# A change to a kernel

A Trainium2 kernel in raw Bass. Each change is traced through the code before it is run; then its result is given, and at the end why.

## The inputs

From the reference program:

~~~python
D_MODEL = 1024
BATCH = 1
SEQ = 512
DEPTH = 2
GRID_W = 64
Q_BLOCK = 128
NORM_EPS = 1e-6
ROPE_THETA = 10000.0
HY_D = 256
HY_ORDER = 2
HY_EMB = 33
HY_BANDS = (HY_EMB - 1) // 2
HY_FILTER_HIDDEN = 64
HY_DECAY_TARGET = 1e-2
HY_FAST_DECAY_PCT = 0.3
HY_SLOW_DECAY_PCT = 1.5
GQA_HEADS = 8
GQA_KV_HEADS = 2
GQA_HEAD_DIM = 64
MLA_HEADS = 4
MLA_Q_RANK = 256
MLA_KV_RANK = 128
MLA_NOPE_DIM = 64
MLA_ROPE_DIM = 32
MLA_V_DIM = 64
D_MIX = HY_D + GQA_HEADS * GQA_HEAD_DIM + MLA_HEADS * MLA_V_DIM
D_FF = 2816
IN_SPLITS = ((HY_ORDER + 1) * HY_D, GQA_HEADS * GQA_HEAD_DIM, GQA_KV_HEADS * GQA_HEAD_DIM,
             GQA_KV_HEADS * GQA_HEAD_DIM, MLA_Q_RANK, MLA_KV_RANK, MLA_ROPE_DIM)
D_IN = 1952
kernel_name = 'hybrid_hyena_gqa_mla_encoder'
F32 = jnp.float32
~~~

The reference program's inputs, by name, type and shape:

~~~text
x: float32 [1, 512, 1024]
mix_pre_norm: float32 [2, 1024]
w_in: float32 [2, 1024, 1952]
hy_conv_w: float32 [2, 3, 768]
hy_conv_b: float32 [2, 768]
hy_filt_w1: float32 [2, 33, 64]
hy_filt_b1: float32 [2, 64]
hy_filt_freq1: float32 [2, 64]
hy_filt_w2: float32 [2, 64, 64]
hy_filt_b2: float32 [2, 64]
hy_filt_freq2: float32 [2, 64]
hy_filt_w3: float32 [2, 64, 1024]
hy_skip: float32 [2, 2, 256]
gqa_q_norm: float32 [2, 64]
gqa_k_norm: float32 [2, 64]
mla_q_a_norm: float32 [2, 256]
mla_w_uq: float32 [2, 256, 384]
mla_kv_a_norm: float32 [2, 128]
mla_w_ukv: float32 [2, 128, 512]
hy_out_norm: float32 [2, 256]
gqa_out_norm: float32 [2, 512]
mla_out_norm: float32 [2, 256]
w_out: float32 [2, 1024, 1024]
mix_post_norm: float32 [2, 1024]
ffn_pre_norm: float32 [2, 1024]
w_up: float32 [2, 1024, 5632]
ffn_conv_w: float32 [2, 3, 5632]
ffn_conv_b: float32 [2, 5632]
w_down: float32 [2, 2816, 1024]
ffn_post_norm: float32 [2, 1024]
~~~

## The kernel

This version passes the check below. Parts that the changes do not touch are left out, as marked.

~~~python
from contextlib import ExitStack
import concourse.bass as bass
import numpy as np
from concourse import mybir
F32 = mybir.dt.float32
F32R = mybir.dt.float32r
ACT = mybir.ActivationFunctionType
ALU = mybir.AluOpType
AX = mybir.AxisListType
P = 128
DM, T, DEPTH = 1024, 512, 2
DC = DM // P
TC = T // P
# ... lines 14 to 16 left out
GH, GKV, GD = 8, 2, 64
MH, MQR, MKVR, MN, MR, MV = 4, 256, 128, 64, 32, 64
MD = MN + MR
DFF = 2816
FC = DFF // P
D_IN = 3 * HD + GH * GD + 2 * GKV * GD + MQR + MKVR + MR
NF = T // 2
WIN = -(-D_IN // P)
C_Q = 3 * HD // P
C_K = C_Q + GH * GD // P
C_V = C_K + 1
C_MQ = C_V + 1
C_MKV = C_MQ + MQR // P
C_MKR = C_MKV + 1
assert C_MKR == WIN - 1 and D_IN - C_MKR * P == MR
ITEM = 8
I_OUT = WIN
I_UP = I_OUT + DC
I_DOWN = I_UP + 2 * FC
DOWN_PARTS = [(0, FC % ITEM)] + [(k, ITEM) for k in range(FC % ITEM, FC, ITEM)]
ITEMS = I_DOWN + DC * len(DOWN_PARTS)
assert DEPTH == 2 and DEPTH * HHID == P
# ... lines 39 to 49 stand in the diff
    return g + 1
def split(lay, n):
    g = lay * ITEMS + n
    return g + 1 - sum(z <= g for z in FOURTH)
HALF = [slice(0, T // 2), slice(T // 2, T)]
def chunk(q, half, c):
    return 2 * (c + 1) if q == 0 else (2 * q + half) * DC + c + 1
PM = {}
_at = 0
for _name, _n in (("mix_pre", DC), ("hy_w", 18), ("hy_b", 6), ("skip", 4), ("mqa", 2), ("mkva", 1),
# ... lines 60 to 77 left out
def build(nc, a, out):
    ctx = ExitStack()
    with ctx:
# ... lines 81 to 132 left out
        qf = sb("qf", [P, GH // 2, T])
# ... lines 134 to 139 left out
        cq = sb("cq", [P, 2, T])
        with ExitStack() as s:
            zraw = sb("zraw", [P, ITEM * P], F32, s)
        ckv = sb("ckv", [P, T])
# ... lines 144 to 163 left out
        with ExitStack() as s:
            with ExitStack() as s2:
                ckh = sb("ckh", [P, T], F32R, s2)
                ckl = sb("ckl", [P, T], F32R, s2)
                cqh = sb("cqh", [P, 2, T], F32R, s2)
                cql = sb("cql", [P, 2, T], F32R, s2)
                q2 = sb("q2", [P, 2, T], F32R, s2)
                uqr = sb("uqr", [P, 2, MH * MD], F32, s2)
                uqh = sb("uqh", [P, 2, MH * MD], F32R, s2)
                uql = sb("uql", [P, 2, MH * MD], F32R, s2)
                ukr = sb("ukr", [P, T], F32, s2)
                ukh = sb("ukh", [P, T], F32R, s2)
                ukl = sb("ukl", [P, T], F32R, s2)
# ... lines 177 to 183 left out
            q3 = sb("q3", [P, 2, T], F32R, s)
# ... lines 185 to 191 left out
        S = {}
        for name in (
                "ident_in", "fconst_in", "fw2_in", "const_in", "x_in0", "x_in1", "x_in2", "x_in3", "pre_in", "par_in", "w3_in",
                "filt_in", "tab_in", "mla_in", "raw0", "raw1", "z_in", "sw_in0", "sw_in1", "kr_in", "mk_in", "mq_in", "out_sem",
                "raw_ok", "const_ok", "x_tr", "x_first", "fst_tr", "pre_tr", "pre_ok", "par_tr", "par_ok", "f_mm", "f_arg", "f_sin",
                "hi_ready", "lo_ready", "z_hi", "z_lo", "pe_item",
                "x_new", "gh_ready", "gl_ready", "xsq", "xsq_used", "xstat", "rbc_ready",
                "y_half", "x_own", "ysq", "ysq_used", "ycopy", "stat_post", "rms_post", "t_ready",
                "evac", "conv1", "conv_done", "nsq", "nstat", "nstd", "nrm", "nperm", "roped", "vtr", "vcopy", "khi", "klo",
                "fc_mm", "fc_done", "fd_mm", "fd_copy", "fd_done",
# ... lines 202 to 208 stand in the diff
            S[name] = sem(name)
        dve_self = S["dve_self"]
        block = ctx.enter_context(nc.Block())
        def one(w, lay):
            return w[bass.ds(lay, 1)]
        SQ_BANKS = [(2, 6), (1, 6)]
        STAT_BANK = [0, 2]
        LAST_BANK = [(DC - 1, 1), (DC - 1, 3)]
        LAG = 4
# ... lines 218 to 221 left out
        GROUPS = [(uc, 0, 2, 0), (qf, 0, 4, 2), (cq, 0, 2, 6)]
        B7 = [("n", 0), ("n", 1), ("pe", 0), ("k", 0), ("k", 1)] + [("v", i) for i in range(TC)]
        B7_FIRST = {1: 0, 2: 2, 4: 3, 7: 6, 8: 7}
# ... lines 225 to 228 left out
        HEADS = GH + MH
        PAIRS = HEADS // 2
        N_TILES = HEADS * TC
        S_BANK = lambda h, sc: 2 + (h * TC + sc) % 3
        N_BANK = lambda h, qc: (h * TC + qc) % 2
        assert N_TILES % 3 == 0 and N_TILES % 2 == 0
        SCALE = MD ** -0.5
        ROW = lambda h: slice(GD, GD + TC) if h < GH else slice(MD, MD + TC)
        @block.sync
        def _(sp):
# ... lines 239 to 244 left out
            def item(lay, n, src, tiles=ITEM, cols=P):
                slot = n % 2
                used = lay * ITEMS + n - 2
                sp.wait_ge(S["lo_ready"], split(0, used - 2 if used in FOURTH else used) + 2)
                dst = raw[:, slot, :].rearrange("p (c n) -> p c n", n=P)[:, 0:tiles, 0:cols]
                sp.dma_start(dst, src.rearrange("o p c n -> (o p) c n")).then_inc(S[f"raw{slot}"], 16)
# ... lines 251 to 269 left out
            for i, n in enumerate(("hy_filt_b1", "hy_filt_freq1", "hy_filt_b2", "hy_filt_freq2")):
# ... lines 271 to 304 left out
            for dst, src in ((b64, "c_b64"), (rope, "c_rope")):
                sp.dma_start(dst[:], a[src]).then_inc(S["const_in"], 16)
            sp.dma_start(TI[:], a["c_ti"]).then_inc(S["tab_in"], 16)
            for lay in range(DEPTH):
# ... lines 309 to 327 left out
                for c in range(2):
                    sp.dma_start(uqr[:, c, 0:MH * MN].rearrange("p (h n) -> p h n", h=MH), uq[c, :, :, 0:MN]
                                 ).then_inc(S["mla_in"], 16)
                    for half in range(2):
                        at, n0 = MH * (MN + half * MR // 2), MN + half * MR // 2
                        sp.dma_start(uqr[:, c, at:at + MH * MR // 2].rearrange("p (h n) -> p h n", h=MH),
                                     uq[c, :, :, n0:n0 + MR // 2]).then_inc(S["mla_in"], 16)
                uk = a["mla_w_ukv"][lay].rearrange("p (h two n) -> two p h n", h=MH, two=2)
                for two in range(2):
                    sp.dma_start(ukr[:, two * MH * MN:(two + 1) * MH * MN].rearrange("p (h n) -> p h n", h=MH), uk[two]
                                 ).then_inc(S["mla_in"], 16)
                for i in range(2):
                    item(lay, I_OUT + i, w_out[bass.ds(lay, 1), :, :, i * P:(i + 1) * P])
                sp.wait_ge(S["evac"], lay * WIN + WIN)
                for half in range(2):
                    to, src = MN + half * MR // 2, MN + (1 - half) * MR // 2
                    sp.dma_start(krs[to:to + MR // 2, :], kr[src:src + MR // 2, :]).then_inc(S["kr_in"], 16)
                sp.wait_ge(S["q_roped"], lay + 1)
                for hh in range(MH):
                    for half in range(2):
                        to, src = MN + half * MR // 2, (half * MH + hh) * MR // 2
                        sp.dma_start(mqf[to:to + MR // 2, hh, :], qpe[src:src + MR // 2, :]).then_inc(S["mq_in"], 16)
                sp.wait_ge(S["roped"], lay * 6 + 6)
                for hh in range(MH):
# ... lines 352 to 358 stand in the diff
                for i in range(4, DC - 1, 2):
                    for j in range(2):
                        item(lay, I_OUT + i + j, w_out[bass.ds(lay, 1), :, :, bass.ds((i + j) * P, P)])
                for j in range(FC):
                    if j != 1:
                        item(lay, I_UP + 2 * j, w_up[bass.ds(lay, 1), :, :, bass.ds(j * P, P)])
                    item(lay, I_UP + 2 * j + 1, w_up[bass.ds(lay, 1), :, :, bass.ds(DFF + j * P, P)])
                for m in range(0, DC - 1, 2):
                    for j in range(2):
                        for i, (k, n) in enumerate(DOWN_PARTS):
                            item(lay, I_DOWN + (m + j) * 3 + i,
                                 w_down[bass.ds(lay, 1), :, k:k + n, bass.ds((m + j) * P, P)], tiles=n)
                if lay < DEPTH - 1:
                    for i in range(2):
                        item(lay, ITEMS + i, w_in[lay + 1:lay + 2, :, :, i * P:(i + 1) * P])
# ... lines 374 to 381 left out
        def _(pool):
# ... lines 383 to 389 left out
            def lo(g, slot):
                pool.wait_ge(S["hi_ready"], split(0, g))
                h, l = (xh[:], xl[:]) if third(0, g) else (wh[:, slot, :], wl[:, slot, :])
                nc.gpsimd.tensor_tensor(l, raw[:, slot, :], h.bitcast(F32), ALU.subtract).then_inc(S["lo_ready"], 1)
# ... lines 394 to 406 left out
            for lay in range(DEPTH):
                for n in range(2, I_OUT - 1, 2):
                    for slot in range(2):
                        lo(lay * ITEMS + n + slot, slot)
                def q_lo(h):
                    half = h % 2
                    rows, other = slice(half * GD, (half + 1) * GD), slice((1 - half) * GD, (2 - half) * GD)
                    pool.wait_ge(S["q2hi"], lay * GH + h + 1)
                    nc.gpsimd.tensor_tensor(Q2[h % 3][other, :], qf[rows, h // 2, :], Q2[h % 3][rows, :].bitcast(F32),
                                            ALU.subtract).then_inc(S["q2lo"], 1)
                def q_again(h):
                    pool.wait_ge(S["q2hi"], lay * GH + h + 1)
                    if h >= 2:
                        pool.wait_ge(S["s_tile"], lay * N_TILES + (h - 1) * TC)
                    nc.gpsimd.tensor_copy(q3[0:GD, h % 2, :], qf[(h % 2) * GD:(h % 2 + 1) * GD, h // 2, :]
                                          ).then_inc(S["q3"], 1)
                    pool.wait_ge(S["q3"], lay * GH + h + 1)
                pool.wait_ge(S["lo_ready"], split(lay, I_OUT - 1) + 2)
                q_lo(0)
                pool.wait_ge(S["q2lo"], lay * GH + 1)
                q_lo(1)
# ... lines 428 to 433 stand in the diff
                pool.wait_ge(S["lo_ready"], split(lay, I_OUT) + 2)
                for h in range(2, GH):
                    q_again(h)
                    if h + 1 < GH:
                        q_lo(h + 1)
                        pool.wait_ge(S["q2lo"], lay * GH + h + 2)
                    if h == 3:
                        nc.gpsimd.memset(mkf[MD:MD + TC, :, :], 1.0).then_inc(S["m_one"], 1)
                        pool.wait_ge(S["m_one"], lay + 1)
                lo(lay * ITEMS + I_OUT + 1, 1)
                for n in range(I_OUT + 2, I_UP + 1, 2):
                    if n == I_OUT + 6:
                        pool.wait_ge(S["z_hi"], lay + 1)
                        nc.gpsimd.tensor_tensor(zl[:], zraw[:], zh[:].bitcast(F32), ALU.subtract).then_inc(S["z_lo"], 1)
                    for slot in range(2):
                        lo(lay * ITEMS + n + slot, slot)
                add(lay, 0)
                for n in range(I_UP + 2, ITEMS + 1 if lay < DEPTH - 1 else ITEMS - 1, 2):
                    for slot in range(2):
                        if n + slot != I_UP + 2:
                            lo(lay * ITEMS + n + slot, slot)
                add(lay, 1)
        @block.scalar
        def _(act):
            A = nc.scalar.activation
            def hi(lay, n, slot):
                g = lay * ITEMS + n
                act.wait_ge(S[f"raw{slot}"], 16 * (g // 2 + 1 - (0 if slot else sum(z < g for z in FOURTH))))
                act.wait_ge(S["pe_item"], freed(lay, n))
                A(xh[:] if third(lay, n) else wh[:, slot, :], raw[:, slot, :], ACT.Copy).then_inc(S["hi_ready"], 1)
            C = Chain(act, S["act_self"])
            def inverse_root(dst, tmp, src, width, bias=True):
                if bias:
                    C.do(A(tmp, src, ACT.Ln, bias=eps[:, 0:1], scale=1.0 / width))
                else:
                    C.do(A(tmp, src, ACT.Ln))
                C.join()
                return A(dst, tmp, ACT.Exp, scale=-0.5 if bias else -1.0)
# ... lines 472 to 479 left out
            def prep_squares(q, lay, n):
                for c in range(DC):
                    if c == 4:
                        hi(lay, n + 1, (n + 1) % 2)
# ... lines 484 to 495 left out
            def last_square(lay, b, half):
# ... lines 497 to 500 left out
                else:
                    act.wait_ge(S["pe_item"], lay * ITEMS + (I_UP if b == 0 else ITEMS) + 2)
# ... lines 503 to 507 left out
            def new_stream(lay, b, n):
# ... lines 509 to 515 left out
                hi(lay, n, n % 2)
                prep(q, off, 1, range(DC))
                prep_squares(q, lay, n)
                if b == 0:
                    hi(lay, n + 2, n % 2)
# ... lines 521 to 537 left out
            for c in range(2, DC):
                x_copy(c)
                x_scale(c)
                if c == 4:
                    hi(0, 0, 0)
                if c == 6:
                    hi(0, 1, 1)
            sines(0)
            for c in range(DC):
# ... lines 547 to 551 left out
                if c == 3:
                    hi(0, 2, 0)
# ... lines 554 to 558 left out
            hi(0, 3, 1)
# ... lines 560 to 564 left out
            for lay in range(DEPTH):
# ... lines 566 to 573 left out
                def squares(i, src):
# ... lines 575 to 579 left out
                    A(sq[:, k % 2, :], src, ACT.Square).then_inc(S["nsq"], 1)
# ... lines 581 to 591 left out
                def q_hi(h):
                    rows = slice((h % 2) * GD, (h % 2 + 1) * GD)
                    if h >= 3:
                        act.wait_ge(S["s_tile"], lay * N_TILES + TC * (h - 2))
# ... lines 596 to 607 left out
                for t in range(WIN):
                    if t >= 3:
                        hi(lay, t + 1, (t + 1) % 2)
# ... lines 611 to 619 left out
                    if i in (C_MQ, C_MQ + 1):
                        squares(i, cq[:, i - C_MQ, :])
                    if i == C_MKV:
                        squares(i, ckv[:])
# ... lines 624 to 636 left out
                    if t == C_K + 4:
# ... lines 638 to 642 left out
                        for dst, src in ((uqh, uqr), (ukh, ukr)):
                            A(dst[:], src[:], ACT.Copy).then_inc(S["mhi"], 1)
                act.wait_ge(S["h_done"], lay * 2 + 2)
                act.wait_ge(S["nrm"], lay * 7 + 6)
                A(cqh[:], cq[:], ACT.Copy).then_inc(S["mhi"], 1)
                def group_square(k):
                    g = 0 if k < 2 else 1 if k < 6 else 2
                    src, _, _, c0 = GROUPS[g]
                    if k >= 2:
                        act.wait_ge(S["gsq_used"], lay * DC + k - 1)
                    A(sq[:, k % 2, :], src[:, k - c0, :], ACT.Square).then_inc(S["gsq"], 1)
# ... lines 654 to 659 left out
                def group_hi(g):
                    src, _, n, c0 = GROUPS[g]
                    for c in range(n):
                        act.wait_ge(S["y_norm"], lay * DC + c0 + c + 1)
                        A(yh[:, c0 + c, :], src[:, c, :], ACT.Copy).then_inc(S["ygh"], 1)
                def bank7(k):
                    kind, i = B7[k]
                    dst, scale = (mqf, 1.0) if kind == "n" else (mkf, SCALE)
                    act.wait_ge(S["b7_full"], lay * len(B7) + k + 1)
                    A(dst[0:MN, 2 * i, :], ps[0:MN, 7, :], ACT.Copy, scale=scale)
                    A(dst[0:MN, 2 * i + 1, :], ps[MN:2 * MN, 7, :], ACT.Copy, scale=scale).then_inc(S["b7_free"], 1)
                def mla_keys(i):
                    if i == 0:
                        act.wait_ge(S["mk_in"], (lay + 1) * 16 * MH)
                    act.wait_ge(S["b7_free"], lay * len(B7) + 4 + i // 2)
                    act.wait_ge(S["s_tile"], lay * N_TILES + TC * (4 + 4 * (i // 2)))
                    A(KMLA[i][0:MD, :], mkf[0:MD, i, :], ACT.Copy).then_inc(S["m_hi"], 1)
                def mla_queries(i):
                    h = GH + i
                    if i == 0:
                        act.wait_ge(S["mq_in"], (lay + 1) * 16 * 2 * MH)
                    act.wait_ge(S["s_tile"], lay * N_TILES + TC * (h - 2))
                    A(Q2[h % 3][0:MD, :], mqf[0:MD, i, :], ACT.Copy).then_inc(S["m_hi"], 1)
                def exp(h, sc):
                    act.wait_ge(S["s_tile"], lay * N_TILES + h * TC + sc + 1)
                    if h >= 4 and sc == 0:
                        act.wait_ge(S["pv"], lay * PAIRS + (h - 4) // 2 + 1)
                        act.wait_ge(S["summed"], lay * HEADS + h - 3)
# ... lines 688 to 694 left out
                act.wait_ge(S["pe_item"], lay * ITEMS + I_OUT + 2)
                for h in range(HEADS):
                    exp(h, 0)
                    if h == 0:
                        hi(lay, I_OUT + 1, 1)
                    if h + 2 < GH:
                        q_hi(h + 2)
                    elif h + 2 < HEADS:
                        mla_keys(h + 2 - GH)
                    exp(h, 1)
                    if h in B7_FIRST and B7[B7_FIRST[h]][0] in ("n", "k"):
                        bank7(B7_FIRST[h])
# ... lines 707 to 711 left out
                    if h == HEADS - 1:
                        group_root(1)
                    exp(h, 3)
                    if h in B7_SECOND and B7[B7_SECOND[h]][0] in ("n", "k"):
                        bank7(B7_SECOND[h])
                    if GH <= h + 2 < HEADS:
                        mla_queries(h + 2 - GH)
                    if h >= 3 and h % 2:
                        inverse((h - 3) // 2)
                    if h == 1:
                        act.wait_ge(S["nrm"], lay * 7 + 7)
                        A(ckh[:], ckv[:], ACT.Copy).then_inc(S["mhi"], 1)
# ... lines 724 to 731 left out
                    if h == 9:
                        act.wait_ge(S["b7_full"], lay * len(B7) + len(B7))
                        group_hi(0)
                    if h == 10:
                        act.wait_ge(S["y_pair"], lay * PAIRS + 4)
                        group_square(5)
                    if h == 11:
                        group_hi(1)
                        act.wait_ge(S["y_pair"], lay * PAIRS + 5)
                        group_square(6)
# ... lines 742 to 753 stand in the diff
                        A(zh[:], zraw[:], ACT.Copy).then_inc(S["z_hi"], 1)
                hi(lay, I_UP + 1, 1)
                new_stream(lay, 0, I_UP + 3)
                tables("gelu_apprx_tanh_and_others")
                for j in range(FC):
                    r = lay * FC + j
                    def tap(k):
                        act.wait_ge(S["f_evac"], r * 2 + k + 1)
                        A(cv[:, k, :], pad[:, k, 1:T + 1], ACT.Identity,
# ... lines 763 to 765 left out
                    if j == 1:
                        hi(lay, I_UP + 7, 1)
                    elif j:
                        hi(lay, j * 2 + (I_UP + 4), 0)
# ... lines 770 to 772 left out
                    if j == 0:
                        hi(lay, I_UP + 6, 0)
                    elif 1 < j < FC - 1:
                        hi(lay, j * 2 + (I_UP + 5), 1)
# ... lines 777 to 779 left out
                for m in range(DC):
                    for i in range(len(DOWN_PARTS)):
                        n = I_DOWN + 3 * m + i
                        if (m or i) and (m < DC - 1 or i < 2) and (lay < DEPTH - 1 or n + 2 < ITEMS):
                            hi(lay, n + 2, n % 2)
                    if m < DC - 1:
                        act.wait_ge(S["pe_item"], lay * ITEMS + I_DOWN + 3 * m + 2 + 3)
                        ysquare(lay, 1, m)
                if lay < DEPTH - 1:
                    hi(lay, ITEMS + 1, 1)
                    new_stream(lay, 1, ITEMS + 2)
# ... lines 791 to 804 left out
        def _(pe):
# ... lines 806 to 846 left out
            def weights(lay, n):
                if lay * ITEMS + n in FOURTH:
# ... lines 849 to 856 left out
            def item_ready(lay, n):
                if lay * ITEMS + n in FOURTH:
# ... lines 859 to 903 left out
            def first_items(lay, q, n, banks):
                lags = (0, 1, 3)[:len(banks)]
                for at in range(2 * DC + lags[-1]):
                    for i, lag in enumerate(lags):
# ... lines 908 to 920 left out
            for lay in range(DEPTH):
                def item(t):
# ... lines 923 to 925 left out
                    def gate(k):
# ... lines 927 to 930 left out
                        if t == WIN - 1 and k == DC - 1:
                            turn_maxima(0)
# ... lines 933 to 949 left out
                def filt_spec(k):
# ... lines 951 to 956 left out
                    src = hsum if k < 2 else hdif
                    for par_ in range(2):
                        for c in range(2):
                            ins = mm(ps[:, b + par_, :], TF[:, par_, c, k * P:(k + 1) * P], src[:, 2 * par_ + c, :],
# ... lines 961 to 995 left out
                def stat(k, chunks, weights, first_sq):
# ... lines 997 to 1000 left out
                    for n, s_ in enumerate(chunks):
                        ins = mm(ps[:, ROOT_BANK[k], :], weights[:], sq[:, s_, :], start=(n == 0), stop=(n == len(chunks) - 1))
                    ins.then_inc(S["nstat"], 1)
                def peaks(h, tiles_):
                    for qc in tiles_:
                        cols = slice(qc * P, (qc + 1) * P)
                        i = h * TC + qc
                        if i < 2:
                            pe.wait_ge(S["evac"], lay * WIN + WIN - 2)
                        else:
                            pe.wait_ge(S["nmax"], lay * N_TILES + i - 1)
                        if qc == 0 and h < GH:
                            pe.wait_ge(S["q2hi"], lay * GH + h + 1)
                            pe.wait_ge(S["q2lo"], lay * GH + h + 1)
                            if h == 0:
                                pe.wait_ge(S["khi"], lay * 4 + 4)
                        if qc == 0 and h >= GH:
                            pe.wait_ge(S["m_hi"], lay * 2 * MH + 2 * (h - GH) + 2)
                        if h < GH:
                            q, k = Q2[h % 3][:, cols], ka[:, h // 4, :]
                        else:
                            q, k = Q2[h % 3][0:MD, cols], KMLA[h - GH][0:MD, :]
                        mm(ps[:, N_BANK(h, qc), :], q, k, start=True, stop=True).then_inc(S["n_tile"], 1)
                def turn_maxima(h):
                    pe.wait_ge(S["nmax"], lay * N_TILES + (h + 1) * TC)
                    mm(ps[ROW(h), N_BANK(h, TC - 1), 0:P], nm[:, h % 2, :], ident[:], start=True, stop=True).then_inc(S["nm_tr"], 1)
                def scores(h, sc):
                    i = h * TC + sc
                    bank = S_BANK(h, sc)
                    if i >= 3:
                        pe.wait_ge(S["p_ready"], lay * N_TILES + i - 2)
                    elif i == 0:
                        pe.wait_ge(S["nstd"], lay * 7 + 6)
                        pe.wait_ge(S["klo"], lay * 3 + 3)
                    elif i == 1:
# ... lines 1036 to 1040 left out
                    if h < GH:
                        mm(ps[:, bank, :], ka[:, h // 4, keys], Q2[h % 3], start=True, stop=False)
                    if sc == 0:
                        if h < GH:
                            pe.wait_ge(S["q3"], lay * GH + h + 1)
                        elif h == GH:
                            pe.wait_ge(S["m_one"], lay + 1)
                        pe.wait_ge(S["nm_row"], lay * HEADS + h + 1)
                    if h < GH:
                        ins = mm(ps[:, bank, :], kb[row, h // 4, keys], q3[row, h % 2, :], start=False, stop=True)
                    else:
                        ins = mm(ps[:, bank, :], mkf[row, h - GH, keys], mqf[row, h - GH, :], start=True, stop=True)
                    ins.then_inc(S["s_tile"], 1)
# ... lines 1054 to 1103 left out
                def free7(use, i):
# ... lines 1105 to 1109 left out
                    if was == "item":
                        pe.wait_ge(S["b7_free"], lay * len(B7) + n + 1)
                    elif was == "den":
                        pe.wait_ge(S["den_inv"], lay * PAIRS + n + 1)
                    else:
                        pe.wait_ge(S["gstd"], lay * 3 + n + 1)
                def group(g):
                    n = GROUPS[g][2]
                    free7("group", g)
                    pe.wait_ge(S["gsq_used"], lay * DC + GROUPS[g][3] + n)
                    mm(ps[:, 7, :], ones, acc[:], start=True, stop=True).then_inc(S["gstat"], 1)
                def bank7(k):
                    kind, i = B7[k]
# ... lines 1123 to 1132 stand in the diff
                        for c in range(2):
                            for w, x in ((uqh, cqh), (uqh, cql), (uql, cqh)):
                                ins = mm(ps[:, 7, :], w[:, c, at:at + P], x[:, c, :], start=(n == 0), stop=(n == last))
                                n += 1
                    elif kind == "k":
                        for n, (w, x) in enumerate(((ukh, ckh), (ukh, ckl), (ukl, ckh))):
                            ins = mm(ps[:, 7, :], w[:, i * P:(i + 1) * P], x[:], start=(n == 0), stop=(n == 2))
                    else:
                        cols = slice(i * P, (i + 1) * P)
                        for n, (w, x) in enumerate(((ckh, ukh), (ckh, ukl), (ckl, ukh))):
                            ins = mm(ps[:, 7, 0:MH * MV], w[:, cols], x[:, MH * MN:], start=(n == 0), stop=(n == 2))
                    ins.then_inc(S["b7_full"], 1)
                def values(p, tiles_):
                    bank = 5 + p % 2
                    if 0 in tiles_:
                        if p == 0:
                            pe.wait_ge(S["evac"], lay * WIN + WIN)
                        elif p == 1:
                            pe.wait_ge(S["nstd"], lay * 7 + 7)
                        else:
                            pe.wait_ge(S["y_pair"], lay * PAIRS + p - 1)
                        if p == GH // 2:
                            pe.wait_ge(S["b7_free"], lay * len(B7) + len(B7))
                        pe.wait_ge(S["p_ready"], lay * N_TILES + (2 * p + 2) * TC)
                    for sc in tiles_:
                        for half in range(2):
                            h = 2 * p + half
                            v = vg[:, sc, (h // 4) * GD:(h // 4 + 1) * GD] if h < GH else mv[:, sc, (h - GH) * MV:(h - GH + 1) * MV]
                            ins = mm(ps[half * GD:(half + 1) * GD, bank, :], v, probT[h % 4][:, sc, :], start=(sc == 0),
# ... lines 1162 to 1171 stand in the diff
                    ins.then_inc(S["den_mm"], 1)
                for h in range(HEADS):
                    after = h + 1 < HEADS
                    p = (h - 2) // 2
                    whole = h >= 2 and h % 2 == 0
                    rest = h >= 3 and h % 2
                    scores(h, 0)
                    if after:
                        peaks(h + 1, [0, 1])
                    scores(h, 1)
                    if h in B7_FIRST:
                        bank7(B7_FIRST[h])
                    if h == 6:
                        group(0)
                    if whole:
                        values(p, [0, 1])
                    if after:
                        peaks(h + 1, [2])
                    scores(h, 2)
# ... lines 1191 to 1202 stand in the diff
                        group(1)
                values(PAIRS - 1, range(TC))
                denominators(PAIRS - 1)
                def gate_out(k):
                    pe.wait_ge(S["ygh"], lay * DC + k + 1)
                    pe.wait_ge(S["ygl"], lay * DC + k + 1)
                pe.wait_ge(S["nmax"], (lay + 1) * N_TILES)
                pe.wait_ge(S["p_ready"], (lay + 1) * N_TILES)
                ready = GROUPS[2][3]
                for m in range(2):
                    tiles(lay, I_OUT + m, m, m, DC, yh, yl, 0, True, True, gate=gate_out, ks=range(ready))
                    if m == 0:
                        group(2)
                for m in range(2):
                    tiles(lay, I_OUT + m, m, m, DC, yh, yl, 0, True, True, gate=gate_out, ks=range(ready, DC))
                pe.wait_ge(S["y_pair"], lay * PAIRS + PAIRS)
                pe.wait_ge(S["gstd"], lay * 3 + 3)
                for m in range(2, DC - 1):
                    tiles(lay, I_OUT + m, m % 2, m, DC, yh, yl, 0, True, True)
                pe.wait_ge(S["ycopy"], lay * 2 * 4 + 4)
                last_item(lay, 0, I_OUT + DC - 1, DC, yh, yl, 0, True)
# ... lines 1224 to 1226 left out
                first_items(lay, lay * 2 + 1, I_UP, (UP_BANK(0, 0), UP_BANK(0, 1), UP_BANK(1, 0)))
                for j in range(1, FC):
                    for k in range(2):
# ... lines 1230 to 1233 left out
                        tiles(lay, j * 2 + (I_UP + k), k, UP_BANK(j, k), DC, gh, gl, 0, True, True,
                              gate=gate_up if j == 2 and k == 0 else None)
                pe.wait_ge(S["rbc_ready"], lay * 2 + 2)
                for m in range(DC):
                    if m == 2:
                        pe.wait_ge(S["f_evac"], lay * 2 * FC + 2 * FC)
                    for i, (k0, n) in enumerate(DOWN_PARTS):
# ... lines 1241 to 1248 left out
                        elif last:
# ... lines 1250 to 1272 left out
        def _(dve):
# ... lines 1274 to 1276 left out
            def operand_lo(q, off, c, half=0):
                cols = HALF[half] if q else slice(0, T)
                dve.wait_ge(S["gh_ready"], chunk(q, half, c))
                stt(out=gl[:, c, cols], in0=xT[:, c, cols], scalar=pm[:, bass.ds(off + c, 1)], in1=gh[:, c, cols].bitcast(F32),
                    op0=ALU.mult, op1=ALU.subtract).then_inc(S["gl_ready"], 1 if q else 2)
# ... lines 1282 to 1329 left out
            def sine_arg(k):
# ... lines 1331 to 1338 left out
                for part in PI2:
                    V.do(stt(out=x, in0=n, scalar=-part, in1=x, op0=ALU.mult, op1=ALU.add))
# ... lines 1341 to 1352 left out
            for lay in range(DEPTH):
# ... lines 1354 to 1356 left out
                def evac(t, dst, rows=P):
                    dve.wait_ge(S["pe_item"], lay * ITEMS + t + 3)
                    if 2 <= t < C_Q:
                        dve.wait_ge(S["conv_done"], lay * 6 + t - 1)
                    if t == C_MKR:
                        stt(out=dst, in0=ps[0:rows, W_BANK[t], :], scalar=SCALE, in1=rbc[0:rows, :], op0=ALU.mult,
                            op1=ALU.mult).then_inc(S["evac"], 1)
                    else:
                        tt(dst, ps[0:rows, W_BANK[t], :], rbc[0:rows, :], ALU.mult).then_inc(S["evac"], 1)
# ... lines 1366 to 1372 left out
                def taps(j):
# ... lines 1374 to 1383 left out
                    tt(hdif[:, j, :], yt[:, 0, :], yt[:, 1, :], ALU.subtract).then_inc(S["fc_done"], 1)
                    V.join()
                def spectrum(k):
# ... lines 1387 to 1392 left out
                    tt(KM[:, ri, :, fc * HD:(fc + 1) * HD], e_, o_, ALU.subtract).then_inc(S["fd_done"], 1)
                def times(x, kk, o, dst):
# ... lines 1395 to 1399 left out
                    V.do(tt(dst[:, 0, :], p1[:, 0, :], p2[:, 1, :], ALU.subtract))
                    V.do(tt(dst[:, 1, :], p1[:, 1, :], p2[:, 0, :], ALU.add))
                    V.join()
                def h_first(o):
# ... lines 1404 to 1406 left out
                    V.do(tt(fb[:], ebuf[:], ps[:, 4:6, :], ALU.subtract))
                    V.join()
                    times(fa, KP, o, ya)
                def h_second(o):
                    times(fb, KM, o, ebuf)
                    V.do(tt(fa[:], ya[:], ebuf[:], ALU.add))
                    tt(fb[:], ya[:], ebuf[:], ALU.subtract).then_inc(S["h_prod"], 1)
# ... lines 1414 to 1426 left out
                def norm(k, parts):
                    dve.wait_ge(S["nstd"], lay * 7 + k + 1)
                    for n, (x, g) in enumerate(parts):
# ... lines 1430 to 1445 left out
                def klo():
                    for kv in range(GKV):
                        rows = slice(kv * GD, (kv + 1) * GD)
                        dve.wait_ge(S["khi"], lay * 4 + 2 * kv + 2)
                        stt(out=kb[0:GD, kv, :], in0=cv[rows, 0, :], scalar=GD ** -0.5, in1=ka[rows, kv, :].bitcast(F32),
                            op0=ALU.mult, op1=ALU.subtract).then_inc(S["klo"], 1)
                    copy(kb[GD:GD + TC, :, :].rearrange("p k t -> p (k t)"), ones[GD:GD + TC, 0:1].to_broadcast([TC, GKV * T])
                         ).then_inc(S["klo"], 1)
                def max_row(h):
                    rows = ROW(h)
                    dst = q3[rows, h % 2, :] if h < GH else mqf[rows, h - GH, :]
                    if h == 0:
                        dve.wait_ge(S["q3"], lay * GH + 1)
                    dve.wait_ge(S["nm_tr"], lay * HEADS + h + 1)
                    tt(dst.rearrange("p (c n) -> p c n", c=TC),
# ... lines 1461 to 1471 stand in the diff
                        nc.vector.reduce_max(nm[:, h % 2, qc:qc + 1], ps[:, N_BANK(h, qc), :], AX.X, negate=True
                                             ).then_inc(S["nmax"], 1)
                def row_sums(h):
                    dve.wait_ge(S["p_ready"], lay * N_TILES + (h + 1) * TC)
                    if h >= 2:
                        dve.wait_ge(S["den_mm"], lay * PAIRS + h // 2)
                    pT = probT[h % 4]
                    tt(tsum[:, h % 2, :, :], pT[:, 0:2, :], pT[:, 2:4, :], ALU.add).then_inc(S["summed"], 1)
                if lay:
                    xsum(lay * 2)
                    taps(0)
                dve.wait_ge(S["rbc_ready"], lay * 2 + 1)
                for t in range(WIN):
# ... lines 1485 to 1493 left out
                    if t == WIN - 1:
                        maxima(0)
                        klo()
                        norm(5, [(cq[:, 0, :], par("mqa", 0)), (cq[:, 1, :], par("mqa", 1))])
                        max_row(0)
                    if t == 0:
                        evac(0, pad[:, 0, 1:T + 1])
                    elif t < C_Q:
                        evac(t, pad[:, t % 2, 1:T + 1])
                    elif t < C_K:
                        evac(t, qf[:, t - C_Q, :])
                    elif t == C_K:
                        evac(t, cv[:, 0, :])
                    elif t == C_V:
                        evac(t, cv[:, 1, :])
                    elif t < C_MKV:
                        evac(t, cq[:, t - C_MQ, :])
                    elif t == C_MKV:
                        evac(t, ckv[:])
                    elif t == C_MKR:
# ... lines 1514 to 1535 left out
                    if t - 3 == C_K:
                        rotate(4, cv[:, 0, :])
                    if t == C_V + 3:
                        dve.wait_ge(S["vtr"], lay + 1)
                        copy(vg[:], ps[:, 3, :].rearrange("p (s n) -> p s n", s=TC)).then_inc(S["vcopy"], 1)
                    if t == 4:
                        spectrum(0)
                        spectrum(1)
                    if t == 6:
                        h_first(0)
# ... lines 1546 to 1552 stand in the diff
                    if k == GROUPS[g][3]:
                        if g:
                            dve.wait_ge(S["gstat"], lay * 3 + g)
                        copy(acc[:], sq[:, k % 2, :]).then_inc(S["gsq_used"], 1)
                    else:
                        dve.wait_ge(S["gsq_used"], lay * DC + k)
                        tt(acc[:], acc[:], sq[:, k % 2, :], ALU.add).then_inc(S["gsq_used"], 1)
                def group_norm(g):
                    src, _, n, c0 = GROUPS[g]
                    dve.wait_ge(S["gstd"], lay * 3 + g + 1)
                    for c in range(n):
                        stt(out=src[:, c, :], in0=src[:, c, :], scalar=par("g_out", c0 + c), in1=groot[g], op0=ALU.mult,
                            op1=ALU.mult).then_inc(S["y_norm"], 1)
                def group_lo(g):
                    src, _, n, c0 = GROUPS[g]
                    for c in range(n):
                        dve.wait_ge(S["ygh"], lay * DC + c0 + c + 1)
                        tt(yl[:, c0 + c, :], src[:, c, :], yh[:, c0 + c, :].bitcast(F32), ALU.subtract).then_inc(S["ygl"], 1)
# ... lines 1571 to 1578 left out
                def bank7(k):
                    kind, i = B7[k]
                    dve.wait_ge(S["b7_full"], lay * len(B7) + k + 1)
                    low, high = slice(0, MN), slice(MN, 2 * MN)
                    if kind == "pe":
                        V.do(tt(yt[:, 0, :], ps[:, 7, :], rope[:, 2, :], ALU.mult))
                        V.do(tt(yt[low, 1, :], ps[high, 7, :], rope[high, 3, :], ALU.mult))
                        V.do(tt(yt[high, 1, :], ps[low, 7, :], rope[low, 3, :], ALU.mult))
                        V.join()
                        nc.vector.sem_inc(S["b7_free"], 1)
                        tt(qpe[:], yt[:, 0, :], yt[:, 1, :], ALU.add).then_inc(S["q_roped"], 1)
                        V.join()
                    else:
                        copy(mv[:, i, :], ps[:, 7, 0:MH * MV]).then_inc(S["b7_free"], 1)
                def pair_out(p):
                    dst = qf[:, p, :] if p < GH // 2 else cq[:, p - GH // 2, :]
                    if p < GH // 2:
                        dve.wait_ge(S["q2lo"], lay * GH + 2 * p + 2)
                    dve.wait_ge(S["pv"], lay * PAIRS + p + 1)
# ... lines 1598 to 1626 stand in the diff
                        group_sum(1)
                    if h == 7:
                        group_norm(0)
                    if h == 8:
                        group_sum(2)
                        group_sum(3)
                        group_sum(4)
                    if h == 9:
                        group_lo(0)
                    if h == 10:
                        group_sum(5)
                    if h == 11:
                        pair_out(PAIRS - 2)
                        row_sums(HEADS - 1)
# ... lines 1641 to 1654 left out
                def f_low(j):
                    dve.wait_ge(S["f_hi"], lay * FC + j + 1)
                    tt(fl[:, j:j + 1, :], fprod[:].rearrange("p (o t) -> p o t", o=1),
                       fh[:, j:j + 1, :].bitcast(F32), ALU.subtract).then_inc(S["f_lo"], 1)
                for j in range(FC):
                    r = lay * FC + j
                    def f_evac(k):
                        dve.wait_ge(S["pe_item"], lay * ITEMS + j * 2 + (I_UP + k + 3))
# ... lines 1663 to 1688 left out
def constants():
# ... lines 1690 to 1716 left out
    lo, hi = np.log(1e-2) / 1.5, np.log(1e-2) / 0.3
    deltas = np.linspace(lo, hi, HD, dtype=np.float32)
# ... lines 1719 to 1749 left out
~~~

## The check

Each version is built for the chip and then run in the instruction-level simulator with its race detector on. The run must end, and the outputs must be finite and agree with the reference within bounds. A version can fail by a data race, a semaphore race, a deadlock, NaN or inf, wrong values, a read of memory that it has not written, or a refusal by the build. The simulator fills memory that was never written with NaN and refuses most reads of bytes that still belong to an earlier tile.

## Change 1, to the kernel above

~~~diff
--- before.py
+++ after.py
@@ -39,11 +39,11 @@
 assert I_OUT % 2 == 0 and I_UP % 2 == 0 and I_DOWN % 2 == 0 and ITEMS % 2 == 0
 FOURTH = [I_UP + 2, ITEMS + I_UP + 2]
 def third(lay, n):
-    return n % ITEMS in (2, I_OUT + DC - 1, I_UP + 3, ITEMS - 1)
+    return n % ITEMS in (2, I_OUT + 2, I_OUT + DC - 1, I_UP + 3, ITEMS - 1)
 def freed(lay, n):
     lay, n = lay + n // ITEMS, n % ITEMS
     g = lay * ITEMS + n
-    if n in (4, I_OUT + DC - 1, I_UP + 1, I_UP + 3, I_UP + 4, I_UP + 5, ITEMS - 1) or (lay > 0 and n == 1):
+    if n in (4, I_OUT + 2, I_OUT + 4, I_OUT + DC - 1, I_UP + 1, I_UP + 3, I_UP + 4, I_UP + 5, ITEMS - 1) or (lay > 0 and n == 1):
         return g - 1
     if n == 2:
         return g
@@ -202,7 +202,7 @@
                 "ha_mm", "hu_copy", "he_mm", "ho_mm", "he_copy", "h_prod", "hc_mm", "h_done",
                 "q2hi", "q2lo", "q3", "m_hi", "m_one", "n_tile", "nmax", "nm_tr", "nm_row", "s_tile", "p_ready", "summed", "pv", "den_mm", "den_inv",
                 "y_pair", "q_roped",
-                "mhi", "mlo", "b7_full", "b7_free",
+                "mhi", "mlo", "mlo_w", "b7_full", "b7_free",
                 "gsq", "gsq_used", "gstat", "gstd", "y_norm", "ygh", "ygl",
                 "f_evac", "f_conv1", "f_conv", "f_gelu", "f_prod", "f_hi", "f_lo",
                 "o_tr", "o_copy", "dve_self", "act_self"):
@@ -352,7 +352,8 @@
                     sp.dma_start(mkf[MN:MD, hh, :], kr[MN:MD, :]).then_inc(S["mk_in"], 16)
                 for i in range(2, 4):
                     item(lay, I_OUT + i, w_out[bass.ds(lay, 1), :, :, i * P:(i + 1) * P])
-                sp.wait_ge(S["mlo"], lay * 4 + 4)
+                sp.wait_ge(S["mlo"], lay * 2 + 2)
+                sp.wait_ge(S["mlo_w"], lay * 2 + 2)
                 sp.wait_ge(S["mk_in"], (lay + 1) * 16 * MH)
                 sp.dma_start(zraw[:].rearrange("p (c n) -> p c n", n=P),
                              w_up[lay:lay + 1, :, :, P:2 * P].rearrange("o p c n -> (o p) c n")).then_inc(S["z_in"], 16)
@@ -428,6 +429,11 @@
                 pool.wait_ge(S["q2lo"], lay * GH + 2)
                 q_again(0)
                 q_again(1)
+                for k, (dst, src, hi_) in enumerate(((uql, uqr, uqh), (ukl, ukr, ukh))):
+                    pool.wait_ge(S["q3"], lay * GH + 2)
+                    pool.wait_ge(S["mhi"], lay * 4 + k + 1)
+                    nc.gpsimd.tensor_tensor(dst[:], src[:], hi_[:].bitcast(F32), ALU.subtract).then_inc(S["mlo_w"], 1)
+                pool.wait_ge(S["mlo_w"], lay * 2 + 2)
                 q_lo(2)
                 pool.wait_ge(S["q2lo"], lay * GH + 3)
                 lo(lay * ITEMS + I_OUT, 0)
@@ -742,12 +748,14 @@
                 inverse(PAIRS - 1)
                 act.wait_ge(S["y_pair"], lay * PAIRS + PAIRS)
                 group_square(7)
+                act.wait_ge(S["s_tile"], (lay + 1) * N_TILES)
+                hi(lay, I_OUT + 2, 0)
                 group_root(2)
-                act.wait_ge(S["s_tile"], (lay + 1) * N_TILES)
                 group_hi(2)
                 for m in range(DC - 1):
                     act.wait_ge(S["pe_item"], lay * ITEMS + I_OUT + m + 3)
-                    hi(lay, I_OUT + m + 2, m % 2)
+                    if m:
+                        hi(lay, I_OUT + m + 2, m % 2)
                     ysquare(lay, 0, m)
                     if m == 2:
                         act.wait_ge(S["z_in"], 16 * (lay + 1))
@@ -1123,10 +1131,11 @@
                     free7("item", k)
                     if k == 0:
                         pe.wait_ge(S["mhi"], lay * 4 + 3)
-                        pe.wait_ge(S["mlo"], lay * 4 + 2)
+                        pe.wait_ge(S["mlo"], lay * 2 + 1)
+                        pe.wait_ge(S["mlo_w"], lay * 2 + 2)
                     if k == 3:
                         pe.wait_ge(S["mhi"], lay * 4 + 4)
-                        pe.wait_ge(S["mlo"], lay * 4 + 4)
+                        pe.wait_ge(S["mlo"], lay * 2 + 2)
                     if kind in ("n", "pe"):
                         at = i * P if kind == "n" else MH * MN
                         n, last = 0, 5
@@ -1162,10 +1171,12 @@
                                      stop=(sc == TC - 1))
                     if TC - 1 in tiles_:
                         ins.then_inc(S["pv"], 1)
-                def denominators(p):
+                def denominators(p, turn=None):
                     free7("den", p)
                     pe.wait_ge(S["summed"], lay * HEADS + 2 * p + 2)
                     for part in range(2):
+                        if part and turn:
+                            turn_maxima(turn)
                         for half in range(2):
                             ins = mm(ps[half * GD:(half + 1) * GD, 7, :], ones[:, 0:GD], tsum[:, half, part, :],
                                      start=(part == 0), stop=(part == 1))
@@ -1191,12 +1202,12 @@
                     if after:
                         peaks(h + 1, [3])
                     scores(h, 3)
-                    if after:
+                    if after and not rest:
                         turn_maxima(h + 1)
                     if whole:
                         values(p, [2, 3])
                     if rest:
-                        denominators(p)
+                        denominators(p, h + 1 if after else None)
                     if h in B7_SECOND:
                         bank7(B7_SECOND[h])
                     if h == 10:
@@ -1461,11 +1472,11 @@
                        ps[rows, N_BANK(h, TC - 1), 0:P].unsqueeze(1).to_broadcast([TC, TC, P]),
                        ident[rows, rows].unsqueeze(2).to_broadcast([TC, TC, P]), ALU.mult).then_inc(S["nm_row"], 1)
                 def mla_lo(k):
-                    dst, src, hi_ = ((uql, uqr, uqh), (ukl, ukr, ukh), (cql, cq, cqh), (ckl, ckv, ckh))[k]
-                    dve.wait_ge(S["mhi"], lay * 4 + k + 1)
+                    dst, src, hi_ = ((cql, cq, cqh), (ckl, ckv, ckh))[k]
+                    dve.wait_ge(S["mhi"], lay * 4 + k + 3)
                     tt(dst[:], src[:], hi_[:].bitcast(F32), ALU.subtract).then_inc(S["mlo"], 1)
-                def maxima(h):
-                    for qc in range(TC):
+                def maxima(h, tiles_=range(TC)):
+                    for qc in tiles_:
                         if h >= 2 and qc == 0:
                             dve.wait_ge(S["nm_tr"], lay * HEADS + h - 1)
                         dve.wait_ge(S["n_tile"], lay * N_TILES + h * TC + qc + 1)
@@ -1546,7 +1557,6 @@
                 maxima(1)
                 max_row(1)
                 mla_lo(0)
-                mla_lo(2)
                 def group_sum(k):
                     g = 0 if k < 2 else 1 if k < 6 else 2
                     dve.wait_ge(S["gsq"], lay * DC + k + 1)
@@ -1598,29 +1608,31 @@
                     dve.wait_ge(S["den_inv"], lay * PAIRS + p + 1)
                     tt(dst, ps[:, 5 + p % 2, :], rr[:, p % 2, :], ALU.mult).then_inc(S["y_pair"], 1)
                 for h in range(HEADS):
-                    if h and h + 1 < HEADS:
+                    if h >= 3 and h % 2 and h + 1 < HEADS:
+                        maxima(h + 1, [0, 1])
+                        row_sums(h - 1)
+                        if h in B7_FIRST and B7[B7_FIRST[h]][0] == "v":
+                            bank7(B7_FIRST[h])
+                        maxima(h + 1, [2, 3])
+                        max_row(h + 1)
+                    elif h and h + 1 < HEADS:
                         maxima(h + 1)
                     if h in (1, 2):
                         max_row(h + 1)
-                    if h in B7_FIRST and B7[B7_FIRST[h]][0] in ("pe", "v"):
+                    if h in B7_FIRST and h % 2 == 0 and B7[B7_FIRST[h]][0] in ("pe", "v"):
                         bank7(B7_FIRST[h])
                     if h >= 4 and h % 2 == 0:
                         pair_out((h - 4) // 2)
                         if h + 1 < HEADS:
                             max_row(h + 1)
-                    if h:
+                    if h == 1 or h and h % 2 == 0:
                         row_sums(h - 1)
-                    if h >= 3 and h % 2 and h + 1 < HEADS:
-                        max_row(h + 1)
                     if h in B7_SECOND and B7[B7_SECOND[h]][0] in ("pe", "v"):
                         bank7(B7_SECOND[h])
                     if h == 0:
                         norm(6, [(ckv[:], par("mkva"))])
-                    if h == 1:
+                    if h == 3:
                         mla_lo(1)
-                    if h == 2:
-                        mla_lo(3)
-                    if h == 3:
                         rotate_kr()
                     if h == 5:
                         group_sum(0)
~~~

### Trace

1. The hunks, in order.
- `third` gains I_OUT + 2, so that item uses `xh`/`xl`. `freed` returns g - 1 for I_OUT + 2 and I_OUT + 4.
- A new semaphore `mlo_w` is added.
- SP waits for `mlo` at 2 per layer and `mlo_w` at 2 per layer before the `zraw` load.
- Pool writes `uql` and `ukl` after `q_again(1)`.
- ACT issues `hi(lay, I_OUT + 2, 0)` before `group_root(2)`, after the last `s_tile` wait. The m loop skips m = 0.
- PE `bank7` waits use the new counts.
- `denominators` takes `turn`, and calls `turn_maxima(turn)` between part 0 and part 1. For odd h >= 3 the separate `turn_maxima` call goes.
- DVE `mla_lo` keeps only `cql` and `ckl`. `maxima` takes a tile list.
- The call `mla_lo(2)` before the loop goes.
- The DVE head loop, for odd h >= 3 with a next head, runs two maxima, `row_sums(h - 1)`, two maxima, `max_row(h + 1)`. `mla_lo(1)` moves to h = 3.

2. Items. WIN = 16, so I_OUT = 16 and I_UP = 24. `evac(t)` waits for `pe_item` at t + 3, so item t finished means t + 3.
- Item 18 in `xh` follows item 2 there. The wait at g - 1 = 17 means item 14 is finished, which is later than item 2.
- Item 20 takes slot 0 of `wh`, whose last user is now item 16, finished at 19 = g - 1.
- Item 23 takes `xh` after item 18, finished at 21. Its wait is 22, so it is covered.
- On ACT, the order of `hi` is 17 (h = 0), 18 (tail), 19 (m = 1), the order in which Pool's `lo` loops consume `hi_ready`.

The allocation of `xh` and `xl` is in left-out lines, so whether they share bytes with an attention buffer cannot be settled here.

3. Pool's new subtractions. ACT increments `mhi` for `uqh` (1), `ukh` (2), `cqh` (3), and `ckh` at h == 1 (4). Pool waits for lay * 4 + 1 and lay * 4 + 2, matching `uqh` and `ukh`. DVE's `mla_lo` waits for k + 3, which gives 3 and 4, matching `cqh` and `ckh`.
- The operands are SBUF tensors, so Pool may use them; no PSUM is touched.
- `uqr` and `ukr` were read by ACT before the `mhi` increments, so their bytes have landed by then.
- Could layer 1's write of `uql` overtake layer 0's PE reads? ACT's `b7_full` wait at h == 9 in layer 0 precedes its layer 1 `mhi` increments, and Pool waits on those. That closes it.
- `mlo_w` gets 2 per layer, and PE's `bank7(0)` waits for lay * 2 + 2.

4. DVE's `mlo`. `mla_lo(0)` runs before the head loop and gives 1, the value `bank7` waits for at k == 0. `mla_lo(1)` at h == 3 gives 2, needed at k == 3, which B7_FIRST places at h = 4. So DVE must get through h = 3 before PE's h = 4 can finish. That makes the h = 3 trip the next thing to run by hand.

5. PE at h = 3, layer 0. `p = (h - 2) // 2` = 0, `whole` is false, `rest` is true, `after` is true. PE issues `scores(3, 0)`, `peaks(4, [0, 1])`, `scores(3, 1)`, `peaks(4, [2])`, `scores(3, 2)`, `peaks(4, [3])`, `scores(3, 3)`. `if after and not rest:` skips the separate turn. Then comes `denominators(0, 4)`:
- it waits for `summed` at 2, that is, `row_sums(0)` and `row_sums(1)`;
- part 0: two matmuls into bank 7;
- part 1: `if part and turn:` is true with turn = 4, so `turn_maxima(4)` executes `pe.wait_ge(S["nmax"], lay * N_TILES + (h + 1) * TC)`, a value of 20;
- only then come part 1's two matmuls, and `ins.then_inc(S["den_mm"], 1)` sits on the last of them.

So `den_mm` reaches 1 only after `nmax` reaches 20.

6. DVE at h = 3, layer 0. `nmax` gets one increment per tile. Heads 0 and 1 are done before the loop (8), head 2 at h = 1 (12), head 3 at h = 2 (16). At h = 3 the new branch runs:
- `maxima(h + 1, [0, 1])` gives `nmax` = 18;
- `row_sums(h - 1)` is `row_sums(2)`. It waits for `p_ready` at 12, then `if h >= 2: dve.wait_ge(S["den_mm"], lay * PAIRS + h // 2)`, a value of 1;
- `maxima(h + 1, [2, 3])`, which would give 19 and 20, stands after that wait on the same queue.

Is there another way for `den_mm` to be 1 by then? The printed increment is the one in `denominators`, its first call is `denominators(0, 4)` at PE's h = 3, and the layer is 0, so nothing is carried over. `row_sums(2)` needs the wait because it overwrites `tsum[:, 0]`, which `denominators(0)` reads.

7. The cycle. PE stands in `turn_maxima(4)` with `nmax` at 18 and needs 20. DVE stands in `row_sums(2)` with `den_mm` at 0 and needs 1. The missing two `nmax` increments are behind DVE's wait, and the missing `den_mm` increment is behind PE's wait. The Trainium skill, on the architecture, says that each engine has its own instruction stream and synchronizes only through semaphores. PE's reordering concerns pulling weight loads forward, with matmuls staying in program order, so part 1 cannot pass the waiting turn. The cycle holds on every schedule.

Could the earlier arrangement's order rescue it? In the removed lines, all four tiles of `maxima(4)` preceded `row_sums(2)`. The interleaving is what puts `row_sums` ahead of tiles 2 and 3, and placing the turn inside `denominators` is what makes `den_mm` depend on those tiles.

8. Does the run reach this point? Heads 0 to 2 use the ordinary path: at h = 1, `maxima(2)`, `max_row(2)`, `row_sums(0)`, without a `den_mm` wait; at h = 2, `maxima(3)`, `max_row(3)`, `row_sums(1)`, likewise. `summed` therefore reaches 2, and `denominators(0)` gets past that wait. Its other gate, `free7("den", 0)`, is partly left out. If it blocked, `den_mm` would be stuck at 0 all the same. The `p_ready` value of 12 comes from ACT's exponentials of heads 0 to 2, which the h = 3 work does not hold up.

9. Remaining places.
- `max_row(4)` after the four maxima needs `nm_tr` at 5, which also comes from the blocked turn.
- The tail of the ACT stream (item 18, `group_root(2)`) lies beyond the stall.
- The SP waits on `mlo` at 2 also never pass, since `mla_lo(1)` is behind DVE's stall.

10. Weighing. No printed access before head 3 is left unordered by the diff; the sharing of `xh` is open but comes only after the last head. The certain fault is the circular wait between PE's `turn_maxima(4)` inside `denominators(0, 4)` and DVE's `row_sums(2)` between the two halves of `maxima(4)`, in the first layer. The forecast is that the version stops there and never ends.

Verdict before the run: it deadlocks (chance of passing: 3 in 100).

### Result

The version deadlocked.

~~~text
DeadlockException: Deadlock detected!
simulate(): machine quiescent with 30 timeline(s) still parked — deadlock:
  core 0 I-10406: parked on SemWait { wait: SyncWait { sync_type: semaphore, id: 194, ant_name: Some("den_mm"), wait_mode: sem_ge_imm, wait_value: Some(1), wait_reg: None }, receive_overhead_ns: 7 }
  core 0 I-1483: parked on SemWait { wait: SyncWait { sync_type: semaphore, id: 194, ant_name: Some("den_mm"), wait_mode: sem_ge_imm, wait_value: Some(1), wait_reg: None }, receive_overhead_ns: 8 }
  core 0 I-181: parked on SemWait { wait: SyncWait { sync_type: semaphore, id: 163, ant_name: Some("roped"), wait_mode: sem_ge_imm, wait_value: Some(6), wait_reg: None }, receive_overhead_ns: 0 }
[cut]
~~~

## Trying a fix

Step 7's cycle matches the message: I-10406 and I-1483 want `den_mm` 1 (no engines printed; text cut). `row_sums` must follow all maxima. That also puts `bank7(6)` before `row_sums(6)`, likely needed by `free7("den", 2)`. `row_sums(10)` was lost: `summed` stops at 11, `denominators(5)` needs 12.

~~~diff
--- before.py
+++ after.py
@@ -1611,8 +1611,8 @@
                     if h >= 3 and h % 2 and h + 1 < HEADS:
                         maxima(h + 1, [0, 1])
-                        row_sums(h - 1)
                         if h in B7_FIRST and B7[B7_FIRST[h]][0] == "v":
                             bank7(B7_FIRST[h])
                         maxima(h + 1, [2, 3])
+                        row_sums(h - 1)
                         max_row(h + 1)
                     elif h and h + 1 < HEADS:
@@ -1626,5 +1626,5 @@
                         if h + 1 < HEADS:
                             max_row(h + 1)
-                    if h == 1 or h and h % 2 == 0:
+                    if h == 1 or h == HEADS - 1 or h and h % 2 == 0:
                         row_sums(h - 1)
                     if h in B7_SECOND and B7[B7_SECOND[h]][0] in ("pe", "v"):
~~~

At h = 3 `nmax` reaches 20 before DVE waits for `den_mm`, so PE turns, finishes part 1 and releases `row_sums(2)`. The same order serves h = 5, 7 and 9, and h = 11 again gives `summed` its full 12. No count or buffer size changes. The open risk is the earlier item 18 in `xh`, whose placement is in left-out lines; it looks likelier sound than not. Chance of passing: 80 in 100.

The patched version passed the check.

The pass confirms the patch as a whole; no edit was tested alone, and the patched version was not run on a chip. It cures the wait cycle and gives up `row_sums(h - 1)` between the halves of `maxima(h + 1)`. "must follow all maxima" is too strong: with the turn after `denominators`, `row_sums` could stay between the halves. That is unrun, and if `free7("den", 2)` is read as in the try, it would still need `bank7(6)` ahead of `row_sums(6)`. The printed part of the message shows the waits for `den_mm` but not PE's wait for `nmax`, so that half of the cycle comes from the code. The `free7("den", 2)` reading guessed at left-out lines. "No count" is false: `summed` gains one increment per layer.

## Why change 1 failed

The deciding rule is that a wait holds everything behind it on its queue. Before the change, `maxima(h + 1)` ran whole ahead of `row_sums(h - 1)`. The second rule is a count: each layer owes `summed` one increment per head, and the old `if h:` supplied the one for head 10. The wait cycle would hang a chip too (not run); the Trainium skill on hangs names unsatisfiable semaphore waits as a cause.

The trace in hindsight. Steps 5 to 7 decided the case, and their numbers (12, 16, 18, 20) recount correctly. One false claim is in step 7: "placing the turn inside `denominators` is what makes `den_mm` depend on those tiles". The removed lines already had `turn_maxima(h + 1)` before `denominators(p)` on PE's queue, so `den_mm` needed `nmax` at 20 before the change as well; against that order, the DVE interleaving alone closes the cycle.

The trace also missed a second fault, which the first run did not reach: at h = 11 the new branch is barred by `h + 1 < HEADS`, and `if h == 1 or h and h % 2 == 0:` is false, so `row_sums(10)` is never called. The third edit restores the call.

Step 9 is right that SP's wait on `mlo` never passes, but SP likely does not reach it. The `roped` wait at 6 in the message is likely SP's, which stands earlier on its queue; `rotate_kr()`, behind DVE's stall, likely feeds it.

The sharing of `xh` in step 2 and `free7` in step 8 rested on left-out lines. The patched version keeps item 18 in `xh` and passes, which settles that sharing for the simulator only.

To carry over. When one engine's loop over tiles is split around a call that waits on another engine, check whether that engine must first see the later tiles, through any earlier wait on its queue, before it can give the awaited increment. When a branch is rewritten, count its calls again at the first and last trips.
